# A change to a kernel

A Trainium2 kernel in Tile for eight cores. Each change is traced through the code before it is run; then its result is given, and at the end why.

## The inputs

From the reference program:

~~~python
D_MODEL = 1024
BATCH = 1
SEQ = 512
DEPTH = 1
GRID_W = 64
D_CONV = 512
CONV_K = 31
NA_HEADS = 8
NA_HEAD_DIM = 64
D_NA = NA_HEADS * NA_HEAD_DIM
D_IN = 2 * D_CONV + 3 * D_NA
D_MIX = D_CONV + D_NA
WIN_H = 8
WIN_W = 16
QB = WIN_W
KBW = 2 * WIN_W
N_COL_BLOCKS = GRID_W // QB
N_EXPERTS = 32
TOP_K = 4
D_FF = D_MODEL
SWIGLU_LIMIT = 7.0
SWIGLU_ALPHA = 1.702
MOE_BLOCK = 128
EPS = 1e-5
kernel_name = "hybrid_conformer_conv_natten2d_moe_encoder"
_drawn_inputs = setup_float32
def setup_float32(seed: int = 0) -> dict:
    key = jax.random.key(0)
    ks = jax.random.split(key, 22)
    def nrm(k, shape, scale):
        return jax.random.normal(k, shape, jnp.float32) * scale
    return {
        "x": nrm(ks[0], (BATCH, SEQ, D_MODEL), 1.0),
        "g_mix": 1.0 + nrm(ks[1], (DEPTH, D_MODEL), 0.02),
        "w_in": nrm(ks[2], (DEPTH, D_MODEL, D_IN), D_MODEL ** -0.5),
        "b_in": nrm(ks[3], (DEPTH, D_IN), 0.01),
        "conv_w": nrm(ks[4], (DEPTH, CONV_K, D_CONV), CONV_K ** -0.5),
        "conv_b": nrm(ks[5], (DEPTH, D_CONV), 0.01),
        "ln_g": 1.0 + nrm(ks[6], (DEPTH, D_CONV), 0.02),
        "ln_b": nrm(ks[7], (DEPTH, D_CONV), 0.01),
        "rpb": nrm(ks[8], (DEPTH, NA_HEADS, 2 * WIN_H - 1, 2 * WIN_W - 1), 0.02),
        "w_out": nrm(ks[9], (DEPTH, D_MIX, D_MODEL), D_MIX ** -0.5),
        "b_out": nrm(ks[10], (DEPTH, D_MODEL), 0.01),
        "g_ffn": 1.0 + nrm(ks[11], (DEPTH, D_MODEL), 0.02),
        "w_router": nrm(ks[12], (DEPTH, D_MODEL, N_EXPERTS), D_MODEL ** -0.5),
        "b_router": nrm(ks[13], (DEPTH, N_EXPERTS), 0.01),
        "w_gate": nrm(ks[14], (DEPTH, N_EXPERTS, D_MODEL, D_FF), D_MODEL ** -0.5),
        "b_gate": nrm(ks[15], (DEPTH, N_EXPERTS, D_FF), 0.01),
        "w_up": nrm(ks[16], (DEPTH, N_EXPERTS, D_MODEL, D_FF), D_MODEL ** -0.5),
        "b_up": nrm(ks[17], (DEPTH, N_EXPERTS, D_FF), 0.01),
        "w_down": nrm(ks[18], (DEPTH, N_EXPERTS, D_FF, D_MODEL), D_FF ** -0.5),
        "b_down": nrm(ks[19], (DEPTH, N_EXPERTS, D_MODEL), 0.01),
        "g_final": 1.0 + nrm(ks[20], (D_MODEL,), 0.02),
    }
def setup_float32(seed=0):
    import zlib
    import numpy as np
    out = dict(_drawn_inputs(seed))
    spreads = {}
    factors = {'ln_b': 4.794,
     'rpb': 4.608,
     'b_gate': 8.0,
     'b_up': 8.0,
     'b_down': 8.0,
     'g_final': 8.702,
     'b_in': 2.667}
    for name, (base, spread) in spreads.items():
        noise = np.random.default_rng([zlib.crc32(name.encode()), seed]).standard_normal(out[name].shape)
        drawn = base * np.exp(spread * noise) if base else spread * noise
        out[name] = __import__('jax').numpy.asarray(drawn.astype(out[name].dtype))
    for name, factor in factors.items():
        out[name] = (out[name] * factor).astype(out[name].dtype)
    return out
def setup_inputs():
    return {k: jnp.asarray(v).astype(jnp.bfloat16) for k, v in setup_float32(0).items()}
~~~

## The kernel

This version passes the check below. Parts that the changes do not touch are left out, as marked.

~~~python
import numpy as np
import ml_dtypes
import concourse.bass as bass
from concourse import mybir
F32 = mybir.dt.float32
BF = mybir.dt.bfloat16
I32 = mybir.dt.int32
ACT = mybir.ActivationFunctionType
ALU = mybir.AluOpType
AX = mybir.AxisListType
GROUPS = [list(range(8))]
CORES = ("core_a", "core_b", "hbm")
EPS = 1e-5
START = (0, 8, 24, 32)
def input_shard_spec():
    return {
        "conv_w": (None, None, CORES),
        "conv_b": (None, CORES),
        "rpb": (None, CORES, None, None),
        "w_gate": (None, CORES, None, None),
        "b_gate": (None, CORES, None),
        "w_up": (None, CORES, None, None),
        "b_up": (None, CORES, None),
        "w_down": (None, CORES, None, None),
    }
def _consts():
# ... lines 27 to 29 left out
    iota = np.tile(np.arange(128, dtype=np.float32) - 256, (128, 1))
# ... lines 31 to 38 left out
    b16 = np.tile(np.eye(16, dtype=np.float32), (8, 1))
    mk = masks.transpose(1, 0, 2).reshape(128, 96)
    return np.concatenate([idn, anti, tri, iota, mk, b16], 1).astype(ml_dtypes.bfloat16)
def kernel(tc, ins, outs):
# ... lines 43 to 48 left out
    with (
# ... lines 50 to 52 left out
        tc.tile_pool(name="dp", bufs=1, space=bass.MemoryType.DRAM) as dp,
    ):
        pp_cm = tc.psum_pool(name="pp", bufs=8)
        pp = pp_cm.__enter__()
        def ps(shape, dt=F32):
            return pp.tile(shape, dt, name="ps", tag="ps")
        c71 = cp.tile([1, 1], F32, name="c71")
        nc.vector.memset(c71[:], 71.0)
        nhalf = cp.tile([128, 4], F32, name="nhalf")
        nc.gpsimd.memset(nhalf[:], -0.5)
        def rsqrt_col(ap):
            nc.gpsimd.tensor_tensor(out=ap, in0=ap, in1=nhalf[0:ap.shape[0], 0:ap.shape[1]], op=ALU.pow)
        x_sb = wk.tile([128, 4, 1024], BF, name="x_sb", tag="b8", bufs=3)
        cst = cp.tile([128, 624], BF, name="cst")
# ... lines 67 to 71 left out
        ones_t = cp.tile([128, 128], BF, name="ones")
        ones = ones_t[:]
        id2_t = cp.tile([128, 64], BF, name="id2")
        id2 = id2_t[:]
        sel = cp.tile([128, 4, 64], BF, name="sel")
        junk = wk.tile([128, 1024], BF, name="junk")
# ... lines 78 to 85 left out
        w_in = wk.tile([128, 8, 5, 64], BF, name="w_in", tag="b5", bufs=2)
# ... lines 87 to 90 left out
        gmg = cp.tile([128, 8], BF, name="gmg")
        nc.scalar.dma_start(out=gmg[:], in_=ins["g_mix"].rearrange("o (p k) -> p (o k)", k=8))
        vr = cp.tile([16, 128], BF, name="vr")
# ... lines 94 to 97 left out
        cwr = cp.tile([32, 128], BF, name="cwr")
        rpad = dp.tile([16, padrow], BF, name="rpad")
        rsb = cp.tile([16, padrow], BF, name="rsb")
# ... lines 101 to 106 left out
        onef = cp.tile([128, 128], F32, name="onef")
        nc.gpsimd.memset(onef[:], 1.0)
        nc.gpsimd.memset(ones, 1.0)
        onb = cp.tile([128, 128], BF, name="onb")
        nc.gpsimd.memset(onb[:], 1.0 / 512)
        U = wk.tile([128, 544], BF, name="U", tag="b1", bufs=6)
        nc.gpsimd.memset(U[:], 0.0)
        toep = cp.tile([128, 8, padrow], BF, name="toep")
# ... lines 115 to 119 left out
        rows = cp.tile([33, 1024], BF, name="rows")
        bout = rows[0:1]
        w_rt = cp.tile([128, 8, 32], BF, name="w_rt")
        b_rt = cp.tile([64, 32], BF, name="b_rt")
        bgu = cp.tile([72, 128], BF, name="bgu")
        b_dn = cp.tile([48, 1024], BF, name="b_dn")
        nc.vector.memset(b_dn[:], 0.0)
        gfin = cp.tile([64, 1024], BF, name="gfin")
# ... lines 128 to 138 left out
        SYNC = mybir.DependencyInfo(mybir.DependencyClass.Sync, mybir.DependencyReason.DATA)
        NOSYNC = mybir.DependencyInfo(mybir.DependencyClass.NoSync, mybir.DependencyReason.DATA)
        pieces, stream, deep = [], [], []
        def queue_half(nm, src_, hh, quarters=False):
            t = wp.tile([128, 8, 512], BF, name=nm, tag="w")
            if quarters:
                for c in range(2):
                    for q in range(2):
                        c0 = 512 * hh + 256 * c
                        pieces.append((t[:, 4 * q:4 * q + 4, 256 * c:256 * c + 256], src_[:, 4 * q:4 * q + 4, c0:c0 + 256]))
                return t
            for q in range(4):
                pieces.append((t[:, 2 * q:2 * q + 2, :], src_[:, 2 * q:2 * q + 2, 512 * hh:512 * hh + 512]))
            return t
        def pump(n, after=None):
            for o_, i_ in pieces[:n]:
                d = nc.sync.dma_start(out=o_, in_=i_)
                depth = 4 if len(stream) > 12 and not deep else 7
                if len(stream) >= depth:
                    tc.add_manual_dep(d.ins, stream[-depth].ins.name, SYNC, reason="bound the pieces in flight")
                if stream:
                    tc.add_manual_dep(d.ins, stream[-1].ins.name, NOSYNC, reason="pieces in order")
                if after is not None:
                    tc.add_manual_dep(d.ins, after.ins.name, SYNC, reason="leave the queues to the exchange")
# ... lines 163 to 171 left out
        for hh in range(2):
            t = wp.tile([128, 8, 512], BF, name="w_out", tag="w")
# ... lines 174 to 180 left out
        def queue_gu(e):
            wgu[e] = [[queue_half(f"w{i}", wv_[e][i], b) for i in range(2)] for b in range(2)]
        def queue_d(e):
            wdn[e] = [queue_half("wd", wv_[e][2], b) for b in range(2)]
# ... lines 185 to 190 left out
        queue_d(2)
        wdn[3] = [queue_half("wd", wv_[3][2], b, quarters=True) for b in range(2)]
        pump(24)
        warm = cp.tile([128, 256], BF, name="warm")
        nc.vector.memset(warm[:], 0.0)
        pw = ps([128, 256])
        for _ in range(45):
            nc.tensor.matmul(pw[:, 0:16], lhsT=warm[:, 0:128], rhs=warm[:, 0:16], start=True, stop=True)
        for _ in range(24):
            nc.tensor.matmul(pw[:], lhsT=warm[:, 0:128], rhs=warm[:], start=True, stop=True)
        idf = cp.tile([128, 128], F32, name="idf")
        nc.vector.tensor_copy(out=idf[:], in_=idn)
        for r in (0, 64):
            nc.vector.tensor_copy(out=id2[r:r + 64], in_=idn[r:r + 64, r:r + 64])
        gmf = cp.tile([128, 8], F32, name="gmf")
        nc.vector.tensor_copy(out=gmf[:], in_=gmg[:])
        ssq = cp.tile([128, 4], F32, name="ssq")
        rst = cp.tile([128, 4], F32, name="rst")
        junk2 = wk.tile([128, 1024], BF, name="junk2", tag="b2", bufs=8)
        xT = wk.tile([128, 8, 512], BF, name="xT", tag="b8", bufs=3)
        wh = wk.tile([128, 8, 5, 64], BF, name="wh", tag="b5", bufs=2)
        wl = wk.tile([128, 8, 128], BF, name="wl", tag="b2", bufs=8)
# ... lines 213 to 227 left out
        cwh = cp.tile([128, 32], F32, name="cwh")
# ... lines 229 to 232 left out
        dg = wk.tile([128, 16, 2, 64], BF, name="dg", tag="b4", bufs=3)
        for hh in range(2):
            t_ = nc.gpsimd.tensor_tensor(out=dg[:, 8 * hh:8 * hh + 8], in0=id2.unsqueeze(1).unsqueeze(1).broadcast_to([128, 8, 2, 64]),
                                    in1=cwh[:].rearrange("p (h j) -> p j h", h=2)[:, 8 * hh:8 * hh + 8].unsqueeze(3).broadcast_to([128, 8, 2, 64]), op=ALU.mult)
            tc.add_manual_dep(t_.ins, rs_done.ins.name, SYNC, reason="token scales first")
# ... lines 238 to 242 left out
        rsh = cp.tile([128, 2, 4], BF, name="rsh")
        rsh32 = cp.tile([128, 2, 4], F32, name="rsh32")
# ... lines 245 to 247 left out
        diag = wk.tile([128, 2, 4, 128], BF, name="diag", tag="b2", bufs=8)
# ... lines 249 to 262 left out
        rsb_ = wk.tile([128, 512], F32, name="rs_b", tag="b2", bufs=8)
        nc.scalar.copy(rsb_[:], prs[:])
        nc.tensor.transpose(pcol[:, 0:16], vr[:], cst[0:16, 0:16])
        colv = cp.tile([128, 16], F32, name="colv")
        t_ = nc.vector.tensor_copy(out=colv[:], in_=pcol[:, 0:16])
        tc.add_manual_dep(t_.ins, wl_done.ins.name, SYNC, reason="weights first")
# ... lines 269 to 275 left out
        ag = wk.tile([128, 512], F32, name="ag", tag="b2", bufs=8)
        nc.vector.tensor_tensor(out=ag[:], in0=pag[:], in1=rsb_[:], op=ALU.mult)
        th = wk.tile([64, 512], F32, name="th", tag="b2", bufs=8)
        nc.scalar.activation(out=th[:], in_=ag[64:128], func=ACT.Tanh, bias=colv[64:128, 9:10], scale=0.5)
        a_sb = wk.tile([64, 512], F32, name="a_sb", tag="b2", bufs=8)
# ... lines 281 to 283 left out
        qk = wk.tile([128, 512], F32, name="qk", tag="b2", bufs=8)
        nc.vector.tensor_tensor(out=qk[:], in0=pqk[:], in1=rsb_[:], op=ALU.mult)
        nc.vector.tensor_tensor(out=U[64:128, 15:527], in0=th[:], in1=U[0:64, 15:527], op=ALU.subtract)
        qT = wk.tile([64, 512], BF, name="qT", tag="b1", bufs=6)
        kT = wk.tile([64, 512], BF, name="kT", tag="b1", bufs=6)
        nc.scalar.activation(out=qT[:].rearrange("p (n i q) -> p n i q", n=4, q=16), in_=qk[0:64, :].rearrange("p (i n q) -> p n i q", n=4, q=16), func=ACT.Identity, bias=colv[0:64, 10:11], scale=0.125)
        nc.vector.tensor_scalar(out=kT[:], in0=qk[64:128, :], scalar1=colv[64:128, 11:12], scalar2=None, op0=ALU.add)
        v32 = wk.tile([64, 512], F32, name="v32", tag="b2", bufs=8)
        nc.vector.tensor_tensor(out=v32[:], in0=pvt[:], in1=rsb_[0:64], op=ALU.mult)
        vT = wk.tile([64, 4, 8, 32], BF, name="vT", tag="b2", bufs=8)
# ... lines 294 to 299 left out
        bias = cp.tile([128, 3, 8, 32], BF, name="bias")
# ... lines 301 to 303 left out
        yx = wk.tile([128, 4, 4, 256], BF, name="yx", tag="b8", bufs=3)
        yz = nc.gpsimd.memset(yx[:], 0.0)
        tc.add_manual_dep(yz.ins, bias_done.ins.name, SYNC, reason="not needed early")
        sz = nc.gpsimd.memset(sel[:], 0.0)
        tc.add_manual_dep(sz.ins, yz.ins.name, NOSYNC, reason="not needed early")
        for n in range(4):
            nc.gpsimd.tensor_copy(out=sel[:, n, 16 * n:16 * n + 16], in_=cst[:, 608:624])
        ms = wk.tile([128, 4, 64], BF, name="ms")
        negm = cp.tile([128, 4], F32, name="negm")
        rsum = cp.tile([128, 4], F32, name="rsum")
        rinv = cp.tile([128, 4], F32, name="rinv")
        kv = kT[:].rearrange("p (i c) -> p i c", c=64)
        p_sb = wk.tile([128, 4, 256], BF, name="p_sb", tag="b2", bufs=8)
        pT_sb = wk.tile([128, 4, 2, 128], BF, name="pT_sb", tag="b2", bufs=8)
        v_sb = wk.tile([128, 8, 64], BF, name="v_sb", tag="b1", bufs=6)
        vTf = vT[:].rearrange("p n r c -> p (n r c)")
        pcv, pcx = ps([128, 512]), ps([128, 16])
        def conv_taps(lo, hi):
            for j in range(lo, hi):
                w_ = dg[:, j].rearrange("p h c -> p (h c)")
                nc.tensor.matmul(pcv[:], lhsT=w_, rhs=U[:, j:j + 512], start=j == 0, stop=j == 15)
                nc.tensor.matmul(pcx[:], lhsT=w_, rhs=U[:, j + 512:j + 528], start=j == 0, stop=j == 15)
        def scores(n):
            psc = ps([128, 8, 32])
            nc.tensor.matmul(psc[:], lhsT=anti, rhs=bias[:, (0, 1, 1, 2)[n]], start=True, stop=False)
            nc.tensor.matmul(psc[:], lhsT=qT[:, 128 * n:128 * n + 128], rhs=kv[:, :, START[n]:START[n] + 32], start=False, stop=True)
            nc.vector.tensor_reduce(out=negm[:, n:n + 1], in_=psc[:], axis=AX.XY, op=ALU.max, negate=True)
            nc.scalar.activation(out=p_sb[:, n, :], in_=psc[:].rearrange("p a b -> p (a b)"), func=ACT.Exp, bias=negm[:, n:n + 1], accum_out=rsum[:, n:n + 1])
            nc.vector.reciprocal(out=rinv[:, n:n + 1], in_=rsum[:, n:n + 1])
        def ptrans(n):
            pt = ps([128, 2, 128], BF)
            for hh in range(2):
                nc.tensor.transpose(pt[:, hh, :], p_sb[:, n, 128 * hh:128 * hh + 128], idn)
            nc.vector.tensor_copy(out=pT_sb[:, n], in_=pt[:])
# ... lines 338 to 355 left out
        clo = wk.tile([64, 512], F32, name="clo", tag="b2", bufs=8)
        nc.scalar.copy(clo[:, 0:496], pcv[64:128, 16:512])
        nc.vector.tensor_copy(out=clo[:, 496:512], in_=pcx[64:128, :])
        cT = wk.tile([64, 512], F32, name="cT", tag="b2", bufs=8)
        ct_done = nc.vector.scalar_tensor_tensor(out=cT[:], in0=pcv[0:64, :], scalar=colv[0:64, 13:14], in1=clo[:], op0=ALU.add, op1=ALU.add)
        pbg = ps([128, 72], BF)
        nc.tensor.transpose(pbg[:], bgu[:], cst[0:72, 0:72])
        bgf = cp.tile([128, 4, 8], F32, name="bgf")
        nc.vector.tensor_copy(out=bgf[:].rearrange("p e k -> p (e k)"), in_=pbg[:, 0:32])
        buf1 = cp.tile([128, 4, 8], F32, name="buf1")
        nc.vector.tensor_scalar(out=buf1[:].rearrange("p e k -> p (e k)"), in0=pbg[:, 32:64], scalar1=1.0, scalar2=None, op0=ALU.add)
        gff = cp.tile([128, 8], F32, name="gff")
        nc.vector.tensor_copy(out=gff[:], in_=pbg[:, 64:72])
        wrg = wk.tile([128, 8, 32], F32, name="wrg", tag="b1", bufs=6)
        wrh = wk.tile([128, 2, 8, 32], BF, name="wrh", tag="b1", bufs=6)
        nc.vector.tensor_tensor(out=wrg[:], in0=w_rt[:], in1=gff[:].unsqueeze(2).broadcast_to([128, 8, 32]), op=ALU.mult)
        nc.vector.tensor_copy(out=wrh[:, 0], in_=wrg[:])
        nc.vector.tensor_tensor(out=wrh[:, 1], in0=wrg[:], in1=wrh[:, 0], op=ALU.subtract)
        cr = wk.tile([128, 4, 64], F32, name="cr", tag="b1", bufs=6)
        mr = wk.tile([16, 8, 4, 64], BF, name="mr", tag="b4", bufs=3)
        ph = [ps([64, 512]), ps([64, 512])]
        for hh in range(2):
            nc.tensor.matmul(ph[hh][:], lhsT=idn[:, bass.ds((pidt % 2) * 64, 64)],
                             rhs=x_sb[:, bass.ds(pidt // 2, 1), 512 * hh:512 * hh + 512].rearrange("p o c -> p (o c)"), start=True, stop=False)
            nc.tensor.matmul(ph[hh][:], lhsT=ones[0:1, 0:64], rhs=bout[:, 512 * hh:512 * hh + 512], start=False, stop=False)
        pw2 = ps([128, 256])
        def fillers(n, after):
            for _ in range(n):
                m = nc.tensor.matmul(pw2[:], lhsT=warm[:, 0:128], rhs=warm[:], start=True, stop=True)
                tc.add_manual_dep(m.ins, after.ins.name, NOSYNC, reason="in the pause")
        with tc.collective(replica_groups=GROUPS, shared_outs=[cr[:], mr[:]], sems=2) as cc:
            inc_b = cc.remote_dma_broadcast_einops(mr[:], ms[:], remote_sem=cc.sems[1], rearrange="R (S q) n c -> S q R n c")
            inc_a = cc.remote_dma_broadcast_einops(cr[:], cT[:], remote_sem=cc.sems[0], rearrange="R (b c) (S t) -> S (R c) b t", sizes={"c": 16})
            cc.wait_inc(cc.sems[1], inc_b, acquire=[mr[:]])
            pm = ps([64, 8, 4, 16], BF)
            for r in range(8):
                for n in range(4):
                    m = nc.tensor.transpose(pm[:, r, n, :], mr[:, r, n, :], cst[0:16, 0:16])
            pmv = pm[:].rearrange("p r n q -> p r (n q)")
            mA = wk.tile([128, 4, 64], BF, name="mA")
            fillers(5, m)
            cc.wait_inc(cc.sems[0], inc_a, acquire=[cr[:]])
            def attn_part(hh, after):
                for r in range(4):
                    m = nc.tensor.matmul(ph[hh][:], lhsT=mA[:, r, :], rhs=w_out[hh][:, 4 + r, :], start=False, stop=False)
                    if r == 0:
                        tc.add_manual_dep(m.ins, after.ins.name, NOSYNC, reason="statistics first")
            crb = wk.tile([128, 4, 64], BF, name="crb", tag="b1", bufs=6)
            t_ = nc.vector.tensor_copy(out=crb[:], in_=cr[:])
            t2_ = nc.vector.tensor_copy(out=mA[0:64], in_=pmv[:, 0::2, :])
            tc.add_manual_dep(t2_.ins, t_.ins.name, NOSYNC, reason="statistics first")
            nc.scalar.copy(mA[64:128], pmv[:, 1::2, :])
            pmu = ps([128, 64])
            for r in range(4):
                m = nc.tensor.matmul(pmu[:], lhsT=onb[:], rhs=crb[:, r, :], start=r == 0, stop=r == 3)
            attn_part(0, m)
            pump(4)
            pump(16, after=ct_done)
            dlt = wk.tile([128, 4, 64], F32, name="dlt", tag="b1", bufs=6)
            nc.vector.tensor_tensor(out=dlt[:], in0=cr[:], in1=pmu[:].unsqueeze(1).broadcast_to([128, 4, 64]), op=ALU.subtract)
            sq = cp.tile([128, 4, 64], BF, name="sq")
            nc.scalar.activation(out=sq[:], in_=dlt[:], func=ACT.Square)
            pvar = ps([64, 1])
            for r in range(4):
                m = nc.tensor.matmul(pvar[:], lhsT=sq[:, r, :], rhs=onb[:, 0:1], start=r == 0, stop=r == 3)
            attn_part(1, m)
            rv = cp.tile([64, 1], F32, name="rv")
            nc.vector.tensor_scalar(out=rv[:], in0=pvar[:], scalar1=EPS, scalar2=None, op0=ALU.add)
            rsqrt_col(rv[:])
            rdg = cp.tile([64, 64], F32, name="rdg")
            nc.vector.tensor_scalar(out=rdg[:], in0=idf[0:64, 0:64], scalar1=rv[:], scalar2=None, op0=ALU.mult)
            ry = ps([128, 64])
            m = nc.tensor.matmul(ry[:], lhsT=onef[0:64, :], rhs=rdg[:], start=True, stop=True)
            fillers(11, m)
            nc.vector.tensor_tensor(out=dlt[:], in0=dlt[:], in1=ry[:].unsqueeze(1).broadcast_to([128, 4, 64]), op=ALU.mult)
            thz = wk.tile([128, 4, 64], F32, name="thz", tag="b1", bufs=6)
            zz = wk.tile([128, 4, 64], F32, name="zz", tag="b1", bufs=6)
            mT = wk.tile([128, 2, 4, 64], BF, name="mT", tag="b1", bufs=6)
            for r0 in (0, 2):
                for r in (r0, r0 + 1):
                    nc.scalar.activation(out=thz[:, r], in_=dlt[:, r], func=ACT.Tanh, scale=colv[:, r:r + 1], bias=colv[:, 4 + r:5 + r])
                    nc.vector.tensor_scalar(out=zz[:, r], in0=dlt[:, r], scalar1=colv[:, r:r + 1], scalar2=colv[:, 4 + r:5 + r], op0=ALU.mult, op1=ALU.add)
                rr = slice(r0, r0 + 2)
                nc.vector.scalar_tensor_tensor(out=thz[:, rr], in0=thz[:, rr], scalar=1.0, in1=zz[:, rr], op0=ALU.add, op1=ALU.mult)
                nc.vector.tensor_copy(out=mT[:, 0, rr], in_=thz[:, rr])
            nc.vector.tensor_tensor(out=mT[:, 1], in0=thz[:], in1=mT[:, 0], op=ALU.subtract)
            def out_proj(hh, s_, rs):
                for r in rs:
                    nc.tensor.matmul(ph[hh][:], lhsT=mT[:, s_, r, :], rhs=w_out[hh][:, r, :], start=False, stop=s_ == 1 and r == 3)
            out_proj(0, 0, (0, 1))
            out_proj(1, 0, (0, 1))
            for hh in range(2):
                out_proj(hh, 0, (2, 3))
                out_proj(hh, 1, range(4))
        h_sb = wk.tile([64, 1024], F32, name="h_sb", tag="b4", bufs=3)
        hss = cp.tile([64, 2], F32, name="hss")
        hb = cp.tile([64, 1024], BF, name="hb")
        nc.vector.tensor_copy(out=h_sb[:, 0:512], in_=ph[0][:])
        nc.scalar.copy(h_sb[:, 512:1024], ph[1][:])
        xall = wk.tile([128, 4, 1024], BF, name="xall", tag="b8", bufs=3)
        ga = cp.tile([6, 4, 8, 16], F32, name="ga")
        gT = cp.tile([48, 64], F32, name="gT")
        with tc.collective(replica_groups=GROUPS, shared_outs=[xall[:], ga[:]], sems=2) as cc:
            px = [ps([128, 4, 64]), ps([128, 4, 64])]
            xr = wk.tile([128, 2, 8, 64], BF, name="xr", tag="b2", bufs=8)
            plg = ps([64, 32])
            pw2 = ps([128, 256])
            def logits(a_, b_, ks, start=False, stop=False):
                for k in ks:
                    nc.tensor.matmul(plg[:], lhsT=xr[:, a_, k, :], rhs=wrh[:, b_, k, :], start=start and k == ks[0], stop=stop and k == ks[-1])
            for hh in range(2):
                sl = slice(512 * hh, 512 * hh + 512)
                ks = range(4 * hh, 4 * hh + 4)
                for k in ks:
                    m = nc.tensor.transpose(px[hh][:, k - 4 * hh, :], h_sb[:, 128 * k:128 * k + 128], idf[0:64, 0:64])
                if hh == 0:
                    fillers(5, m)
                nc.vector.scalar_tensor_tensor(out=junk[0:64, sl], in0=h_sb[:, sl], scalar=1.0 / 1024, in1=h_sb[:, sl], op0=ALU.mult, op1=ALU.mult, accum_out=hss[:, hh:hh + 1])
                nc.scalar.copy(xr[:, 0, ks[0]:ks[-1] + 1], px[hh][:])
                nc.vector.tensor_tensor(out=xr[:, 1, ks[0]:ks[-1] + 1], in0=px[hh][:], in1=xr[:, 0, ks[0]:ks[-1] + 1], op=ALU.subtract)
                hb_done = nc.scalar.copy(hb[:, sl], h_sb[:, sl])
                logits(0, 0, ks, start=hh == 0)
                logits(0, 1, ks)
                logits(1, 0, ks, stop=hh == 1)
            inc_a = cc.remote_dma_broadcast_einops(xall[:], hb[:], remote_sem=cc.sems[0], repeat="R (n q) c -> S (R q) n c", sizes={"q": 16})
            pump(1, after=hb_done)
            o_, i_ = pieces[0]
            pieces[0:1] = [(o_[:, k:k + 1], i_[:, k:k + 1]) for k in range(2)]
            pump(1)
            deep.append(True)
            for hh in range(2):
                pgf = ps([64, 512])
                nc.tensor.matmul(pgf[:], lhsT=ones[32:33, 0:64], rhs=rows[32:33, 512 * hh:512 * hh + 512], start=True, stop=True)
                nc.scalar.copy(gfin[:, 512 * hh:512 * hh + 512], pgf[:])
            for _ in range(12):
                nc.tensor.matmul(pw2[:], lhsT=warm[:, 0:128], rhs=warm[:], start=True, stop=True)
            hr = cp.tile([64, 1], F32, name="hr")
            nc.vector.scalar_tensor_tensor(out=hr[:], in0=hss[:, 0:1], scalar=EPS, in1=hss[:, 1:2], op0=ALU.add, op1=ALU.add)
            rsqrt_col(hr[:])
            lg = cp.tile([64, 32], F32, name="lg")
            nc.vector.scalar_tensor_tensor(out=lg[:], in0=plg[:], scalar=hr[:], in1=b_rt[:], op0=ALU.mult, op1=ALU.add)
            t8 = cp.tile([64, 8], F32, name="t8")
            nc.vector.max(out=t8[:], in_=lg[:])
            nm = cp.tile([64, 1], F32, name="nm")
            nc.vector.tensor_scalar(out=nm[:], in0=t8[:, 0:1], scalar1=-1.0, scalar2=None, op0=ALU.mult)
            ex = cp.tile([64, 32], F32, name="ex")
            nc.scalar.activation(out=ex[:], in_=lg[:], func=ACT.Exp, bias=nm[:])
            gs = cp.tile([64, 1], F32, name="gs")
            gt = cp.tile([64, 8, 6], F32, name="gt")
            gtv = gt[:, :, 0:4]
            nc.gpsimd.tensor_copy(out=gt[:, :, 4], in_=hr[:].broadcast_to([64, 8]))
            nc.vector.scalar_tensor_tensor(out=gtv, in0=lg[:].rearrange("p (s e) -> p s e", e=4), scalar=t8[:, 3:4],
                                           in1=ex[:].rearrange("p (s e) -> p s e", e=4), op0=ALU.is_ge, op1=ALU.mult, accum_out=gs[:])
            gt_done = nc.vector.tensor_copy(out=gt[:, :, 5], in_=gs[:].broadcast_to([64, 8]))
            pgt = ps([48, 64])
            m = nc.tensor.transpose(pgt[:], gt[:].rearrange("p s e -> p (s e)"), idf[0:64, 0:64])
            fillers(4, m)
            nc.vector.tensor_copy(out=gT[:], in_=pgt[:])
            inc_b = cc.remote_dma_broadcast_einops(ga[:], gT[:], remote_sem=cc.sems[1], rearrange="R (S e) (n q) -> S e n R q", sizes={"q": 16})
            gn = cp.tile([64, 48], F32, name="gn")
            nc.vector.reciprocal(out=gs[:], in_=gs[:])
            nc.vector.tensor_scalar(out=gn[:], in0=gt[:].rearrange("p s e -> p (s e)"), scalar1=gs[:], scalar2=None, op0=ALU.mult)
            pgt2 = ps([48, 64])
            m = nc.tensor.transpose(pgt2[:], gn[:], idf[0:64, 0:64])
            fillers(3, m)
            gTb = cp.tile([48, 64], BF, name="gTb")
            nc.scalar.copy(gTb[:], pgt2[:])
            pp_cm.__exit__(None, None, None)
            p2_cm = tc.psum_pool(name="p2", bufs=1)
            p2 = p2_cm.__enter__()
            B = [p2.tile([128, 512], F32, name=f"B{i}", tag=f"B{i}") for i in range(8)]
            nc.vector.memset(B[0][:], 0.0)
            nc.vector.memset(B[1][:], 0.0)
            hbias = wk.tile([64, 1024], F32, name="hbias", tag="b4", bufs=3)
            for hh in range(2):
                sl = slice(512 * hh, 512 * hh + 512)
                nc.tensor.matmul(B[6 + hh][0:64, :], lhsT=gTb[:], rhs=b_dn[:, sl], start=True, stop=True)
                nc.scalar.copy(hbias[:, sl], B[6 + hh][0:64, :])
            for i in range(2):
                nc.tensor.matmul(B[2][:, 256 * i:256 * i + 256], lhsT=warm[:, 0:128], rhs=warm[:], start=True, stop=True)
            cc.wait_inc(cc.sems[1], inc_b, acquire=[ga[:]])
            cc.wait_inc(cc.sems[0], inc_a, acquire=[xall[:]])
        pgn = B[0][:, 0:24].rearrange("p (n e) -> p n e", e=6)
        for n in range(4):
            last = nc.tensor.transpose(pgn[:, n, :], ga[:, n].rearrange("e r q -> e (r q)"), idf[0:6, 0:6])
        for i in range(2):
            d = nc.tensor.matmul(B[3][:, 256 * i:256 * i + 256], lhsT=warm[:, 0:128], rhs=warm[:], start=True, stop=True)
            tc.add_manual_dep(d.ins, last.ins.name, NOSYNC, reason="in the pause")
        nreg = [nc.tensor.shape_register(e) for e in range(4)]
        nxreg = nc.tensor.shape_register(4)
        nc.tensor.move_shape([nxreg], [[(1, 1)]])
        mk = cp.tile([128, 4, 4], BF, name="mk")
        nc.vector.tensor_scalar(out=mk[:], in0=pgn[:, :, 0:4], scalar1=0.0, scalar2=None, op0=ALU.is_gt)
        rs16 = cp.tile([128, 4], BF, name="rs16")
        nc.vector.tensor_copy(out=rs16[:], in_=pgn[:, :, 4])
        rsf = cp.tile([128, 4], F32, name="rsf")
        nc.vector.tensor_copy(out=rsf[:], in_=rs16[:])
        pct = B[2][0:1, 0:4]
        for n in range(4):
            nc.tensor.matmul(pct, lhsT=ones[:, 0:1], rhs=mk[:, n, :], start=n == 0, stop=n == 3)
        ppos = B[1][:, 0:16].rearrange("p (n e) -> p n e", e=4)
        for n in range(4):
            for m in range(n):
                nc.tensor.matmul(ppos[:, n, :], lhsT=ones, rhs=mk[:, m, :], start=m == 0, stop=False)
            last = nc.tensor.matmul(ppos[:, n, :], lhsT=tri, rhs=mk[:, n, :], start=n == 0, stop=True)
        for i in range(6, 6 + 10):
            d = nc.tensor.matmul(B[min(i, 15) // 2][:, 256 * (i % 2):256 * (i % 2) + 256], lhsT=warm[:, 0:128], rhs=warm[:], start=True, stop=True)
            tc.add_manual_dep(d.ins, last.ins.name, SYNC, reason="after the slots")
        cnt = cp.tile([1, 4], mybir.dt.uint8, name="cnt")
        nc.vector.tensor_scalar(out=cnt[:], in0=pct, scalar1=1.0, scalar2=128.0, op0=ALU.max, op1=ALU.min)
        ovt = cp.tile([1, 1], F32, name="ovt")
        nc.vector.tensor_reduce(out=ovt[:], in_=pct, axis=AX.X, op=ALU.max)
        nov = cp.tile([1, 2], I32, name="nov")
        nc.vector.tensor_scalar(out=nov[:, 0:1], in0=ovt[:], scalar1=1.0, scalar2=127.0, op0=ALU.max, op1=ALU.add)
        nc.vector.tensor_scalar(out=nov[:, 1:2], in0=nov[:, 0:1], scalar1=7, scalar2=None, op0=ALU.arith_shift_right)
        nfill = cp.tile([1, 1], I32, name="nfill")
        nsum = cp.tile([1, 1], F32, name="nsum")
        nc.scalar.activation(out=junk[0:1, 0:4], in_=pct, func=ACT.Copy, scale=-0.25, accum_out=nsum[:])
        nc.scalar.activation(out=nsum[:], in_=nsum[:], func=ACT.Tanh, bias=c71[0:1, :])
        nc.scalar.activation(out=nfill[:], in_=nsum[:], func=ACT.Copy, bias=128.0, scale=127.0)
        pos = cp.tile([128, 4, 4], F32, name="pos")
        nc.vector.scalar_tensor_tensor(out=pos[:], in0=mk[:], scalar=-256.0, in1=ppos, op0=ALU.mult, op1=ALU.add)
        P = wk.tile([128, 4, 4, 128], BF, name="P", tag="b5", bufs=2)
        def one_hot(eng, n):
            for e in range(4):
                r_ = eng.tensor_scalar(out=P[:, n, e, :], in0=iota, scalar1=pos[:, n, e:e + 1], scalar2=rsf[:, n:n + 1], op0=ALU.is_equal, op1=ALU.mult)
            return r_
        gtok = cp.tile([128, 4, 6], F32, name="gtok")
        nc.vector.tensor_copy(out=gtok[:], in_=pgn)
        def gates_over_rs2():
            ri2 = cp.tile([128, 4], F32, name="ri2")
            nc.vector.scalar_tensor_tensor(out=ri2[:], in0=rsf[:], scalar=2.0, in1=rsf[:], op0=ALU.mult, op1=ALU.mult)
            nc.vector.tensor_tensor(out=ri2[:], in0=ri2[:], in1=gtok[:, :, 5], op=ALU.mult)
            nc.vector.reciprocal(out=ri2[:], in_=ri2[:])
            gtokb = cp.tile([128, 4, 4], BF, name="gtokb")
            nc.vector.tensor_tensor(out=gtokb[:], in0=gtok[:, :, 0:4], in1=ri2[:].unsqueeze(2).broadcast_to([128, 4, 4]), op=ALU.mult)
            return gtokb
        packed = nc.tensor.value_load(cnt[:].bitcast(I32))
        vals = [(packed >> (8 * e)) & 255 for e in range(4)]
        nc.tensor.move_shape(nreg, [[(1, v)] for v in vals])
        nblk = nc.values_load(nov[0:1, 1:2], min_val=1, max_val=4)
        def overflow_block(e, posr, gtokb):
            pe_ = cp.tile([128, 4], F32, name="pe_")
            ge_ = cp.tile([128, 4], BF, name="ge_")
            bg_ = cp.tile([128, 8], F32, name="bg_")
            bu_ = cp.tile([128, 8], F32, name="bu_")
            one = bass.ds(e, 1)
            nc.vector.tensor_copy(out=pe_[:].unsqueeze(2), in_=posr[:, :, one])
            nc.vector.tensor_copy(out=ge_[:].unsqueeze(2), in_=gtokb[:, :, one])
            nc.vector.tensor_copy(out=bg_[:].unsqueeze(1), in_=bgf[:, one, :])
            nc.vector.tensor_copy(out=bu_[:].unsqueeze(1), in_=buf1[:, one, :])
            wq_ = [ins[nm][0, one].rearrange("o (k p) f -> p (o k) f", p=128) for nm in ("w_gate", "w_up", "w_down")]
            P2 = wk.tile([128, 4, 128], BF, name="P2", tag="b1", bufs=6)
            for n in range(4):
                nc.vector.tensor_scalar(out=P2[:, n, :], in0=iota, scalar1=pe_[:, n:n + 1], scalar2=rsf[:, n:n + 1], op0=ALU.is_equal, op1=ALU.mult)
            xg2 = wk.tile([128, 8, 128], BF, name="xg2", tag="b2", bufs=8)
            with tc.For_i(0, 8, 1) as k_:
                pk = B[3][:, 0:128]
                xk = wk.tile([128, 4, 128], BF, name="xk", tag="b2", bufs=8)
                gk = cp.tile([128, 1], F32, name="gk")
                nc.vector.tensor_copy(out=xk[:], in_=xall[:, :, bass.ds(k_ * 128, 128)])
                nc.vector.tensor_copy(out=gk[:], in_=gff[:, bass.ds(k_, 1)])
                for n in range(4):
                    nc.tensor.matmul(pk, lhsT=xk[:, n, :], rhs=P2[:, n, :], start=n == 0, stop=n == 3)
                nc.vector.tensor_scalar(out=xg2[:, bass.ds(k_, 1), :], in0=pk.unsqueeze(1), scalar1=gk[:], scalar2=None, op0=ALU.mult)
            pg2 = B[4][:, 0:1]
            for n in range(4):
                nc.tensor.matmul(pg2, lhsT=P2[:, n, :], rhs=ge_[:, n:n + 1], start=n == 0, stop=n == 3)
            gs2 = cp.tile([128, 1], F32, name="gs2")
            nc.vector.tensor_copy(out=gs2[:], in_=pg2)
            PT2 = wk.tile([128, 4, 128], BF, name="PT2", tag="b1", bufs=6)
            pt = B[5][:, 0:256].bitcast(BF).rearrange("p (n s) -> p n s", n=4)
            for n in range(4):
                nc.tensor.transpose(pt[:, n, :], P2[:, n, :], idn)
            nc.vector.tensor_copy(out=PT2[:], in_=pt)
            def cols(i, c):
                w_ = wk.tile([128, 8, 128], BF, name="w2", tag="b2", bufs=8)
                nc.gpsimd.dma_start(out=w_[:], in_=wq_[i][:, :, bass.ds(c * 128, 128)])
                return w_
            hT2 = wk.tile([128, 8, 128], BF, name="hT2", tag="b2", bufs=8)
            with tc.For_i(0, 8, 1) as f_:
                p2_ = [B[3][:, 0:128], B[4][:, 0:128]]
                for i in range(2):
                    w_ = cols(i, f_)
                    for k in range(8):
                        nc.tensor.matmul(p2_[i], lhsT=w_[:, k, :], rhs=xg2[:, k, :], start=k == 0, stop=k == 7)
                g2 = wk.tile([128, 3, 128], F32, name="g2", tag="b2", bufs=8)
                bb_ = cp.tile([128, 2], F32, name="bb_")
                nc.vector.tensor_copy(out=bb_[:, 0:1], in_=bg_[:, bass.ds(f_, 1)])
                nc.vector.tensor_copy(out=bb_[:, 1:2], in_=bu_[:, bass.ds(f_, 1)])
                nc.vector.tensor_scalar(out=g2[:, 0], in0=p2_[0], scalar1=bb_[:, 0:1], scalar2=7.0, op0=ALU.add, op1=ALU.min)
                nc.scalar.activation(out=g2[:, 1], in_=g2[:, 0], func=ACT.Tanh, scale=0.851)
                nc.vector.tensor_scalar(out=g2[:, 2], in0=p2_[1], scalar1=bb_[:, 1:2], scalar2=-6.0, op0=ALU.add, op1=ALU.max)
                nc.vector.tensor_scalar(out=g2[:, 2], in0=g2[:, 2], scalar1=8.0, scalar2=None, op0=ALU.min)
                nc.vector.scalar_tensor_tensor(out=g2[:, 0], in0=g2[:, 1], scalar=1.0, in1=g2[:, 0], op0=ALU.add, op1=ALU.mult)
                nc.vector.tensor_tensor(out=hT2[:, bass.ds(f_, 1), :], in0=g2[:, 0:1], in1=g2[:, 2:3], op=ALU.mult)
            y2 = wk.tile([128, 1024], BF, name="y2", tag="b2", bufs=8)
            with tc.For_i(0, 8, 1) as c_:
                w_ = cols(2, c_)
                py = B[3][:, 0:128]
                for f in range(8):
                    nc.tensor.matmul(py, lhsT=hT2[:, f, :], rhs=w_[:, f, :], start=f == 0, stop=f == 7)
                nc.vector.tensor_scalar(out=y2[:, bass.ds(c_ * 128, 128)], in0=py, scalar1=gs2[:], scalar2=None, op0=ALU.mult)
            for n in range(4):
                for hh in range(2):
                    sl = slice(512 * hh, 512 * hh + 512)
                    py = B[4 + hh][:]
                    nc.tensor.matmul(py, lhsT=PT2[:, n, :], rhs=y2[:, sl], start=True, stop=True)
                    yq = yx[:, 2 * hh:2 * hh + 2, n, :]
                    nc.vector.tensor_tensor(out=yq, in0=py.rearrange("p (q c) -> p q c", q=2), in1=yq, op=ALU.add)
        with tc.If(nblk > 1, preferred_fallthrough_block=False):
            posr = cp.tile([128, 4, 4], F32, name="posr")
            nc.vector.scalar_tensor_tensor(out=posr[:], in0=mk[:], scalar=-2000.0, in1=pos[:], op0=ALU.mult, op1=ALU.add)
            nc.vector.tensor_scalar(out=posr[:], in0=posr[:], scalar1=2000.0, scalar2=None, op0=ALU.add)
            gtb_ = gates_over_rs2()
            nc.tensor.move_shape([nxreg], [[(1, 512)]])
            with tc.For_i(1, nblk, 1):
                nc.vector.tensor_scalar(out=posr[:], in0=posr[:], scalar1=-128.0, scalar2=None, op0=ALU.add)
                with tc.For_i(0, 4, 1) as e_:
                    overflow_block(e_, posr, gtb_)
        pump(1000, after=gt_done)
        p3 = one_hot(nc.gpsimd, 3)
        for n in range(3):
            one_hot(nc.vector, n)
        xg = wk.tile([128, 8, 512], BF, name="xg", tag="b8", bufs=3)
        def gather(k, n):
            for e in range(4):
                nc.tensor.matmul(B[k][:, 128 * e:128 * e + 128].shape_from_register(nreg[e]), lhsT=xall[:, n, 128 * k:128 * k + 128],
                                 rhs=P[:, n, e, :].shape_from_register(nreg[e]), start=n == 0 and e == 0, stop=n == 2 and e == 3)
        for k in range(8):
            gather(k, 0)
        for k in range(8):
            gather(k, 1)
        nfreg = nc.tensor.shape_register(5)
        nc.tensor.move_shape([nfreg], [[(1, nc.tensor.value_load(nfill[0:1, 0:1]))]])
        for k in range(8):
            for n in (3, 2):
                gather(k, n)
            if k % 2:
                nc.vector.tensor_scalar(out=xg[:, k, :], in0=B[k][:], scalar1=gff[:, k:k + 1], scalar2=None, op0=ALU.mult)
            else:
                nc.scalar.activation(out=xg[:, k, :], in_=B[k][:], func=ACT.Copy, scale=gff[:, k:k + 1])
        gtokb = gates_over_rs2()
        y_sb = wk.tile([128, 4, 1024], BF, name="y_sb", tag="b8", bufs=3)
        hT = [wk.tile([128, 8, 128], BF, name=f"hT{i}", tag="b2", bufs=8) for i in range(2)]
        gsl = cp.tile([128, 4], F32, name="gsl")
        PT = wk.tile([128, 4, 4, 128], BF, name="PT", tag="b5", bufs=2)
        hst = wk.tile([128, 1024], BF, name="hst", tag="b2", bufs=8)
        r_ = nc.gpsimd.tensor_tensor(out=h_sb[:], in0=h_sb[:], in1=hbias[:], op=ALU.add)
        tc.add_manual_dep(r_.ins, p3.ins.name, SYNC, reason="one-hot blocks first")
        nc.gpsimd.tensor_copy(out=hst[0:64], in_=h_sb[:])
        nc.gpsimd.tensor_tensor(out=hst[64:128], in0=h_sb[:], in1=hst[0:64], op=ALU.subtract)
        for e1 in range(4):
            pt = B[4 + e1][:, 0:256].bitcast(BF).rearrange("p (n s) -> p n s", n=4)
            for n in range(4):
# ... lines 711 to 716 left out
        def gate_up(e, b, between=None):
# ... lines 718 to 727 left out
            g1 = wk.tile([128, 4, 128], BF, name="g1", tag="b1", bufs=6)
            u1 = wk.tile([128, 4, 128], BF, name="u1", tag="b1", bufs=6)
            t1 = wk.tile([128, 4, 128], BF, name="t1", tag="b2", bufs=8)
# ... lines 731 to 737 left out
            while late:
                f_ = late.pop(0)()
                if e < 4:
                    tc.add_manual_dep(f_.ins, st.ins.name, SYNC, reason="next half first")
            def finish():
                r_ = nc.vector.tensor_scalar(out=u1[:], in0=u1[:], scalar1=-6.0, scalar2=8.0, op0=ALU.max, op1=ALU.min)
                nc.vector.tensor_tensor(out=u1[:], in0=g1[:], in1=u1[:], op=ALU.mult)
                nc.vector.scalar_tensor_tensor(out=hte[:, 4 * b:4 * b + 4, :], in0=t1[:], scalar=1.0, in1=u1[:], op0=ALU.add, op1=ALU.mult)
                return r_
            late.append(finish)
        def down(e, hh):
# ... lines 749 to 757 left out
            yT = wk.tile([128, 4, 128], BF, name="yT", tag="b1", bufs=6)
# ... lines 759 to 763 left out
        def to_slots(e, hh, yT):
            pt = (B[6 + hh][:, 0:256] if e < 2 else B[5][:, 256 * hh:256 * hh + 256]).bitcast(BF)
            for c in range(4):
                nc.tensor.transpose(pt[:, 128 * c:128 * c + 128], yT[:, c, :], idn)
            return scale_y(e, hh, pt)
        def scale_y(e, hh, src):
            sl = slice(512 * hh, 512 * hh + 512)
            if e == 2 and hh:
                for i in range(2):
                    nc.vector.tensor_scalar(out=y_sb[:, e, Q[2 + i]], in0=src[:, 256 * i:256 * i + 256], scalar1=gsl[:, e:e + 1], scalar2=None, op0=ALU.mult)
            elif hh != (e == 1):
                return nc.vector.tensor_scalar(out=y_sb[:, e, sl], in0=src, scalar1=gsl[:, e:e + 1], scalar2=None, op0=ALU.mult)
            else:
                return nc.scalar.activation(out=y_sb[:, e, sl], in_=src, func=ACT.Copy, scale=gsl[:, e:e + 1])
        def fill():
            for _ in range(2):
                nc.tensor.matmul(B[5][:, 256:512].shape_from_register(nfreg), lhsT=warm[:, 0:128], rhs=warm[:].shape_from_register(nfreg), start=True, stop=True)
        gate_up(0, 0)
        gate_up(0, 1)
# ... lines 783 to 794 left out
        def slots_1():
            to_slots(1, 0, yT[0])
            to_slots(1, 1, yT[1])
        gate_up(3, 0, slots_1)
        ysend = wp.tile([128, 4, 1024], BF, name="ysend", tag="w")
        yr = wp.tile([128, 4, 1024], BF, name="yr", tag="w")
        oall = wp.tile([128, 4, 1024], BF, name="oall", tag="w")
        hs = wp.tile([64, 1024], BF, name="hs", tag="w")
        osc = wp.tile([128, 4, 1024], BF, name="osc", tag="w")
        fall = cp.tile([128, 4, 1], F32, name="fall")
        fss = cp.tile([64, 4], F32, name="fss")
        fs = cp.tile([64, 1], F32, name="fs")
        fr = cp.tile([64, 1], F32, name="fr")
        ov = out.rearrange("o (p n) d -> (o p) n d", n=4)
        L, R_ = slice(0, 512), slice(512, 1024)
        Q = [slice(256 * q, 256 * q + 256) for q in range(4)]
        QB = (2, 6, 0, 2)
        def scatter(q, es, b0=None, last=3, first=0):
            b0 = QB[q] if b0 is None else b0
            for e in es:
                for n in range(4):
                    d = B[b0 + n // 2][:, 256 * (n % 2):256 * (n % 2) + 256]
                    m = nc.tensor.matmul(d, lhsT=PT[:, e, n, :], rhs=y_sb[:, e, Q[q]], start=e == first and n % 2 == 0 and n <= 2 * (e == 0), stop=e == last and n % 2 == 1)
                    if e == 0 and n % 2:
                        nc.tensor.matmul(B[b0 + n // 2][:].shape_from_register(nxreg), lhsT=idn,
                                         rhs=yx[:, q, n - 1:n + 1, :].rearrange("p n c -> p (n c)").shape_from_register(nxreg), start=False, stop=False)
            return m
        part = wk.tile([128, 4, 256], BF, name="part", tag="b2", bufs=8)
        def park():
            scatter(3, (0, 1), 4, 1)
            nc.scalar.copy(part[:, 0:2], B[4][:].rearrange("p (n c) -> p n c", n=2))
            nc.vector.tensor_copy(out=part[:, 2:4], in_=B[5][:].rearrange("p (n c) -> p n c", n=2))
        def unpark():
            nc.tensor.matmul(B[QB[3] + 1][:], lhsT=idn, rhs=part[:, 2:4, :].rearrange("p n c -> p (n c)"), start=True, stop=False)
        def quarter_down(q):
            py = B[4][:, 256 * (q % 2):256 * (q % 2) + 256].rearrange("p (c s) -> p c s", c=2)
            for f in range(8):
                for c in range(2):
                    c0 = 256 * (q % 2) + 128 * c
                    nc.tensor.matmul(py[:, c, :].shape_from_register(nreg[3]), lhsT=wdn[3][q // 2][:, f, c0:c0 + 128],
                                     rhs=hT[1][:, f, :].shape_from_register(nreg[3]), start=f == 0 and c == 0, stop=f == 7 and c == 1)
            yT = wk.tile([128, 2, 128], BF, name="yT", tag="b1", bufs=6)
            nc.scalar.copy(yT[:], py)
            return yT
        def quarter_slots(q, yT):
            pt = B[5][:, 128 * q:128 * q + 128].bitcast(BF)
            for c in range(2):
                nc.tensor.transpose(pt[:, 128 * c:128 * c + 128], yT[:, c, :], idn)
            nc.vector.tensor_scalar(out=y_sb[:, 3, Q[q]], in0=pt, scalar1=gsl[:, 3:4], scalar2=None, op0=ALU.mult)
        def evac(q):
            nc.vector.tensor_copy(out=ysend[:, 0:2, Q[q]], in_=B[QB[q]][:].rearrange("p (n c) -> p n c", n=2))
            nc.scalar.copy(ysend[:, 2:4, Q[q]], B[QB[q] + 1][:].rearrange("p (n c) -> p n c", n=2))
        def residual(pf, sl):
            m = nc.tensor.matmul(pf, lhsT=id2, rhs=hst[:, sl], start=True, stop=False)
            tc.add_manual_dep(m.ins, last_s.ins.name, NOSYNC, reason="the last quarter first")
        with tc.collective(replica_groups=GROUPS, shared_outs=[yr[:], oall[:], fall[:]], shared_ins=[ysend[:], hs[:], fr[:]], sems=8) as cc:
            pf = [B[i][0:64, 0:256] for i in (6, 5, 7, 4)]
            def send(k, sl):
                return cc.remote_dma_broadcast_einops(yr[:, :, sl], ysend[:, :, sl], remote_sem=cc.sems[k],
                                                      rearrange="R (S q) n c -> S (R q) n c", sizes={"q": 16})
# ... lines 855 to 862 left out
            tc.add_manual_dep(t_.ins, tanh_.ins.name, NOSYNC, reason="the table of the root after the last tanh")
# ... lines 864 to 892 left out
            def gather(q):
# ... lines 894 to 900 left out
                if q == 3:
                    tc.add_manual_dep(h_.ins, r_.ins.name, NOSYNC, reason="the token scales first")
# ... lines 903 to 906 left out
            def publish(k, dst, src):
                return cc.remote_dma_broadcast_einops(dst, src, remote_sem=cc.sems[k], repeat="R (q n) c -> S (R q) n c", sizes={"q": 16})
# ... lines 909 to 925 left out
            def scaled(eng, n, sl):
                if eng is nc.scalar:
                    eng.activation(out=osc[:, n, sl], in_=oall[:, n, sl], func=ACT.Copy, scale=fall[:, n, :])
                else:
                    eng.tensor_scalar(out=osc[:, n, sl], in0=oall[:, n, sl], scalar1=fall[:, n, :], scalar2=None, op0=ALU.mult)
# ... lines 931 to 941 left out
~~~

## The check

Each version is built for the chip and then run in the instruction-level simulator with its race detector on. The run must end, and the outputs must be finite and agree with the reference within bounds. A version can fail by a data race, a semaphore race, a deadlock, NaN or inf, wrong values, a read of memory that it has not written, or a refusal by the build. The simulator fills memory that was never written with NaN and refuses most reads of bytes that still belong to an earlier tile. Tile gives a tile its slot at its first write; tiles of one tag take their slots in the order in which the code first writes them, while other ready work may be reordered; a deadlock over slots is found when the kernel is built.

## Change 1, to the kernel above

~~~diff
--- before.py
+++ after.py
@@ -509,7 +509,7 @@
             gt_done = nc.vector.tensor_copy(out=gt[:, :, 5], in_=gs[:].broadcast_to([64, 8]))
             pgt = ps([48, 64])
             m = nc.tensor.transpose(pgt[:], gt[:].rearrange("p s e -> p (s e)"), idf[0:64, 0:64])
-            fillers(4, m)
+            fillers(0, m)
             nc.vector.tensor_copy(out=gT[:], in_=pgt[:])
             inc_b = cc.remote_dma_broadcast_einops(ga[:], gT[:], remote_sem=cc.sems[1], rearrange="R (S e) (n q) -> S e n R q", sizes={"q": 16})
             gn = cp.tile([64, 48], F32, name="gn")
@@ -517,7 +517,7 @@
             nc.vector.tensor_scalar(out=gn[:], in0=gt[:].rearrange("p s e -> p (s e)"), scalar1=gs[:], scalar2=None, op0=ALU.mult)
             pgt2 = ps([48, 64])
             m = nc.tensor.transpose(pgt2[:], gn[:], idf[0:64, 0:64])
-            fillers(3, m)
+            fillers(0, m)
             gTb = cp.tile([48, 64], BF, name="gTb")
             nc.scalar.copy(gTb[:], pgt2[:])
             pp_cm.__exit__(None, None, None)
@@ -558,7 +558,7 @@
             for m in range(n):
                 nc.tensor.matmul(ppos[:, n, :], lhsT=ones, rhs=mk[:, m, :], start=m == 0, stop=False)
             last = nc.tensor.matmul(ppos[:, n, :], lhsT=tri, rhs=mk[:, n, :], start=n == 0, stop=True)
-        for i in range(6, 6 + 10):
+        for i in range(8, 16):
             d = nc.tensor.matmul(B[min(i, 15) // 2][:, 256 * (i % 2):256 * (i % 2) + 256], lhsT=warm[:, 0:128], rhs=warm[:], start=True, stop=True)
             tc.add_manual_dep(d.ins, last.ins.name, SYNC, reason="after the slots")
         cnt = cp.tile([1, 4], mybir.dt.uint8, name="cnt")
~~~

### Trace

1. The hunks in order.
 - Hunk 1: `fillers(4, m)` becomes `fillers(0, m)` after the `pgt` transpose. It touches `pw2` (PSUM tag "ps", 8 buffers), `warm`, and NoSync edges to `m`.
 - Hunk 2: `fillers(3, m)` becomes `fillers(0, m)` after the `pgt2` transpose. It touches the same objects.
 - Hunk 3: `range(6, 6 + 10)` becomes `range(8, 16)`. It touches the dummy matmuls into the `B` banks and their Sync edges to `last`.

2. Hunks 1 and 2, values. `for _ in range(n)` with n = 0 makes no trip, so no instruction and no edge is made. The removed matmuls wrote only `pw2[:]`. Does anything read `pw2`? In the second collective it is bound by `pw2 = ps([128, 256])`, written by `fillers(5, m)` at hh = 0 and by `for _ in range(12)`, and no printed line reads it. The seven removed writes put zeros (from `nc.vector.memset(warm[:], 0.0)`) where nobody looks.

3. Hunks 1 and 2, slots. Could the loss of late writes upset the "ps" slots?
 - First writes in code order are `px[0]`, `pw2` (still from `fillers(5, m)`), `plg`, `px[1]`, two `pgf`, `pgt`, `pgt2`. That order is unchanged.
 - The last access of `pw2` moves from the third filler after `pgt2` back to the twelfth dummy matmul, so its release needs fewer instructions.
 - Only waits disappear and no tile lives longer, so no new slot cycle can form. The `B` banks taken after `pp_cm.__exit__` wait for fewer accessors of `pw2`.

4. Did a removed filler order real work? The consumers are `tensor_copy(out=gT[:], in_=pgt[:])` and `nc.scalar.copy(gTb[:], pgt2[:])`, and they depend on the transposes through the tiles. The filler edges pointed from fillers to `m`, so nothing else hung on them. `m` is not changed inside `fillers`, and the `ppos` loop later rebinds it by `for m in range(n)`.

5. Hunk 3, by hand.
 - Before: i = 6, 7 give `B[3]` columns 0:256 and 256:512; i = 8, 9 give `B[4]`; i = 14, 15 give `B[7]`.
 - After: i = 8 gives bank index 4, columns 0:256; i = 11 gives bank 5, columns 256:512; i = 15 gives bank 7, columns 256:512.
 - Lost are both halves of `B[3]`.

6. Is the loss of `B[3]` visible? `gather(k, n)` writes `B[k][:, 128 * e:128 * e + 128].shape_from_register(nreg[e])`, so only v columns of each 128 are written, where v is 1 to 128. The evacuation reads all of `B[k][:]`: for k = 3, `nc.vector.tensor_scalar(out=xg[:, k, :], in0=B[k][:], ...)`. Columns past v must therefore hold finite bytes beforehand. The start flag clears bits rather than data over the bank, as the Trainium skill's PSUM page states, so old bytes stay readable.

7. Who fills each bank now?
 - B[0] and B[1]: the two `nc.vector.memset` lines, over 128 × 512.
 - B[2]: `for i in range(2)` before the waits, columns 0:256 and 256:512.
 - B[3]: the block after the `pgn` transposes, `nc.tensor.matmul(B[3][:, 256 * i:256 * i + 256], lhsT=warm[:, 0:128], ...)`, i = 0 and 1, all 128 partitions and 512 columns.
 - B[4] to B[7]: the reduced loop, including partitions 64:128 of B[6] and B[7], which the `hbias` matmuls leave out.
 
 The removed pair wrote the same zeros into `B[3]` a second time. The suspicion closes on the B[3] pause loop.

8. Does anything dirty `B[3]` between that loop and the gather? `pct` is in B[2], `ppos` in B[1], `pgn` in B[0]. `overflow_block` writes `B[3][:, 0:128]` in the conditional only, with finite products. If it runs, unwritten columns keep finite leftovers, as they would have before, since the removed pair came ahead of the `If`. Leftovers land in slots past the count.

9. Ordering of `B[3]`. Its zeroing and the gather are both TensorE writes to one tile, and matmuls complete in program order. The reader takes its dependency on the tile, which includes the gather. The removed Sync edges to `last` ended at the removed instructions, so no reader of `B[1]` or `pos` loses a wait. `d` is not used by a later printed line at that level; lines 711 to 716 are left out, and nothing printed points to them needing it.

10. Weighing. Each removed matmul is dead: `pw2` has no reader, and `B[3]` is already zeroed over its full extent. No operand or shape is new. The riskiest access is the full read of `B[3][:]` at k = 3, closed by the B[3] pause loop. A pass is expected.

Verdict before the run: it passes the check (chance of passing: 96 in 100).

### Result

The version passed the check.

## Why change 1 passed

A near version read memory that it had not written, or went out of bounds:

~~~text
concourse.bass_interp.WorkerFailure: Worker process crashed during simulation: 1 (exit code 1), 2 (exit code 1), 3 (exit code 1), 4 (exit code 1), 5 (exit code 1), 6 (exit code 1), 7 (exit code 1), 8 (exit code 1)
Worker 1 raised RuntimeError: Attempt to read data for psum tensor B7_864 (id: 46) accessed memory that's potentially conflicting with
- ps_307 (line 58, id: 3)
- ps_522 (line 58, id: 18)
~~~

From that version to this one:

~~~diff
--- before.py
+++ after.py
@@ -509,5 +509,6 @@
             gt_done = nc.vector.tensor_copy(out=gt[:, :, 5], in_=gs[:].broadcast_to([64, 8]))
             pgt = ps([48, 64])
-            nc.tensor.transpose(pgt[:], gt[:].rearrange("p s e -> p (s e)"), idf[0:64, 0:64])
+            m = nc.tensor.transpose(pgt[:], gt[:].rearrange("p s e -> p (s e)"), idf[0:64, 0:64])
+            fillers(0, m)
             nc.vector.tensor_copy(out=gT[:], in_=pgt[:])
             inc_b = cc.remote_dma_broadcast_einops(ga[:], gT[:], remote_sem=cc.sems[1], rearrange="R (S e) (n q) -> S e n R q", sizes={"q": 16})
@@ -516,5 +517,6 @@
             nc.vector.tensor_scalar(out=gn[:], in0=gt[:].rearrange("p s e -> p (s e)"), scalar1=gs[:], scalar2=None, op0=ALU.mult)
             pgt2 = ps([48, 64])
-            nc.tensor.transpose(pgt2[:], gn[:], idf[0:64, 0:64])
+            m = nc.tensor.transpose(pgt2[:], gn[:], idf[0:64, 0:64])
+            fillers(0, m)
             gTb = cp.tile([48, 64], BF, name="gTb")
             nc.scalar.copy(gTb[:], pgt2[:])
@@ -536,5 +538,8 @@
         pgn = B[0][:, 0:24].rearrange("p (n e) -> p n e", e=6)
         for n in range(4):
-            nc.tensor.transpose(pgn[:, n, :], ga[:, n].rearrange("e r q -> e (r q)"), idf[0:6, 0:6])
+            last = nc.tensor.transpose(pgn[:, n, :], ga[:, n].rearrange("e r q -> e (r q)"), idf[0:6, 0:6])
+        for i in range(2):
+            d = nc.tensor.matmul(B[3][:, 256 * i:256 * i + 256], lhsT=warm[:, 0:128], rhs=warm[:], start=True, stop=True)
+            tc.add_manual_dep(d.ins, last.ins.name, NOSYNC, reason="in the pause")
         nreg = [nc.tensor.shape_register(e) for e in range(4)]
         nxreg = nc.tensor.shape_register(4)
@@ -554,5 +559,5 @@
                 nc.tensor.matmul(ppos[:, n, :], lhsT=ones, rhs=mk[:, m, :], start=m == 0, stop=False)
             last = nc.tensor.matmul(ppos[:, n, :], lhsT=tri, rhs=mk[:, n, :], start=n == 0, stop=True)
-        for i in range(6, 6 + 8):
+        for i in range(8, 16):
             d = nc.tensor.matmul(B[min(i, 15) // 2][:, 256 * (i % 2):256 * (i % 2) + 256], lhsT=warm[:, 0:128], rhs=warm[:], start=True, stop=True)
             tc.add_manual_dep(d.ins, last.ins.name, SYNC, reason="after the slots")
~~~

The weak point is zeroing of the eight `B` banks before the ragged gather. `gather(k, n)` writes only as many columns of each 128 as `nreg[e]` says, yet the evacuation reads `in_=B[k][:]` whole. So every element of the bank must already have been written through its own tile.

For `B[3]`, `range(8, 16)` drops i = 6 and 7, and the pause loop `for i in range(2)` after the `pgn` transposes writes both halves over 128 partitions. For `B[4]` to `B[7]`, i = 8 to 15 cover each bank once per half.

The near version had `range(6, 6 + 8)`, i = 6 to 13, which ends at `B[6]`. `B[7]` then had only the `hbias` matmul into partitions 0:64, leaving 64:128 unwritten beyond the gathered columns. Its message names exactly that tile, `B7_864`, conflicting with the earlier `ps_307` and `ps_522`. The reading instruction is not named; likely it is the k = 7 evacuation, `in0=B[k][:]`.

The deciding rule, a refused read of bytes that still belong to an earlier tile, comes from the check's text and the message. That `start` clears bits rather than data is from the Trainium skill's PSUM page.

On a chip. No chip run of this version is shown, and a pass in the simulator leaves that open.

The trace in hindsight. Steps 6 and 7 decided it: the full read of each bank, and a writer listed for all eight. The recount agrees: seven fillers removed, i = 8 to 15 over `B[4]` to `B[7]`, two pause matmuls over `B[3]`. Step 7 also noted that the `hbias` matmuls leave out partitions 64:128, the gap that the near version's missing i = 14 and 15 exposed. Step 9 mentions left-out lines 711 to 716 but rests on printed edges. The pass settles the slot doubt of step 3, at the build, and the `B[3]` doubt of step 6, in the simulator.

To carry over. When dummy matmuls are trimmed in a kernel whose later matmuls write a run-time number of columns and whose evacuation reads the whole bank, list for each bank who writes all its partitions and columns first, because some fillers are also the initialisation.
